# A change to a kernel

A Trainium2 kernel in raw Bass. Each change is traced through the code before it is run; then its result is given, and at the end why.

## The inputs

From the reference program:

~~~python
D_MODEL = 1024
BATCH = 1
SEQ = 512
DEPTH = 2
DEC_BATCH = 1
DEC_SEQ = 64
PAST_LEN = 128
CHUNK = 64
N_PAR_LAYERS = (DEPTH + 1) // 2
N_GM_LAYERS = DEPTH // 2
POOL_WINDOWS = (2, 4, 8, 16)
POOL_GROUPS = 4
POOL_GROUP_DIM = D_MODEL // 8
POOL_WIDTH = POOL_GROUPS * POOL_GROUP_DIM
POOL_STATE = max(POOL_WINDOWS) - 1
N_HEADS = 8
HEAD_DIM = D_MODEL // 16
N_KV_HEADS = 4
Q_PER_KV = N_HEADS // N_KV_HEADS
ATT_WIDTH = N_HEADS * HEAD_DIM
N_IDX_HEADS = 8
IDX_DIM = 64
TOPK_MAX = 256
Q_BLOCK = 128
ROPE_THETA = 500000.0
MIX_WIDTH = POOL_WIDTH + ATT_WIDTH
GM_CHUNK = 128
GM_HALF = D_MODEL
GM_GROUPS = 8
GM_GROUP_DIM = GM_HALF // GM_GROUPS
N_EXPERT_GROUPS = 4
EXPERTS_PER_GROUP = 8
N_EXPERTS = N_EXPERT_GROUPS * EXPERTS_PER_GROUP
TOPK_IN_GROUP = 2
D_EXPERT = D_MODEL // 4
MOE_BLOCK = 128
RMS_EPS = 1e-6
LN_EPS = 1e-5
kernel_name = "hybrid_pool_dsa_gmlp_hmoe_stream_step"
~~~

The reference program's inputs, by name, type and shape:

~~~text
x_prompt: float32 [1, 512, 1024]
x_sample: float32 [1, 64, 1024]
cache_k: float32 [1, 1, 128, 4, 64]
cache_v: float32 [1, 1, 128, 4, 64]
cache_idx_k: float32 [1, 1, 128, 64]
state_pool: float32 [1, 1, 15, 512]
norm_mix: float32 [2, 1024]
norm_ffn: float32 [2, 1024]
norm_final: float32 [1024]
par_w_in: float32 [1, 1024, 2120]
par_pool_w: float32 [1, 4, 128, 128]
par_pool_scale: float32 [1, 512]
par_w_out: float32 [1, 1024, 1024]
gm_w_in: float32 [1, 1024, 2048]
gm_ln_g: float32 [1, 1024]
gm_ln_b: float32 [1, 1024]
gm_ws: float32 [1, 8, 128, 128]
gm_bs: float32 [1, 8, 128]
gm_w_out: float32 [1, 1024, 1024]
moe_router_group: float32 [2, 1024, 4]
moe_router_expert: float32 [2, 1024, 32]
moe_w_gate: float32 [2, 32, 1024, 256]
moe_w_up: float32 [2, 32, 1024, 256]
moe_w_down: float32 [2, 32, 256, 1024]
~~~

## The kernel

This version passes the check below. Parts that the changes do not touch are left out, as marked.

~~~python
from contextlib import ExitStack
import numpy as np
import concourse.bass as bass
from concourse import mybir
F32 = mybir.dt.float32
F32R = mybir.dt.float32r
BF16 = mybir.dt.bfloat16
I32 = mybir.dt.int32
U32 = mybir.dt.uint32
ALU = mybir.AluOpType
ACT = mybir.ActivationFunctionType
AX = mybir.AxisListType
P = 128
D = 1024
C = D // P
TP, TS = 512, 64
T = TP + TS
PAST = 128
ROWS = [P] * (TP // P) + [TS]
T0 = [P * j for j in range(len(ROWS))]
NT = len(ROWS)
PW_ = 512
NG = 4
HIST = 15
# ... lines 25 to 27 left out
QC = QKV // 4
OQ, OK_, OV, OQI, OKI, OWI = 0, 512, 768, 1024, 1536, 1600
NE, EG, NGRP = 32, 8, 4
FE = 256
BLK = 64
PAIRS = NE * BLK // P
MAIN = NE * BLK
NOV = 18
NPB = PAIRS + NOV // 2 + 1
OOB = 1 << 15
# ... lines 38 to 42 left out
LINE = HIST + TP + HIST + TS
XP0, XS0 = HIST, HIST + TP + HIST
HALF = T // 2
SCALE = HD ** -0.5
CON = {}
# ... lines 48 to 54 stand in the diff
def constants():
    con = np.zeros((P, NCON), np.float32)
    def put(name, a):
        lo, hi = CON[name]
        con[:, lo:hi] = a
    put("ident", np.eye(P))
    half = 8
    inv = (np.float32(1.0) / (np.float32(500000.0) ** (np.arange(half, dtype=np.float32) / np.float32(half)))).astype(np.float32)
    pos = np.stack([np.arange(P) + P * j for j in range(4)] + [PAST + np.arange(P)], 1).astype(np.float32)
    ang = (pos[:, :, None] * inv[None, None, :]).astype(np.float32)
    put("cos", np.cos(ang).reshape(P, -1))
    put("sin", np.sin(ang).reshape(P, -1))
    r = np.arange(P)
    put("tri", (r[:, None] <= r[None, :]))
    put("upper", (r[:, None] < r[None, :]))
    put("ones", 1.0)
    e = np.arange(NE)
    put("iota", r)
# ... lines 73 to 83 stand in the diff
    es = ExitStack()
    with es:
        sb = lambda name, shape, dt=F32: es.enter_context(nc.sbuf_tensor(name, shape, dt))
        sem = lambda name: es.enter_context(nc.semaphore(name))
        ps = [es.enter_context(nc.psum_tensor(f"bank{i}", [P, 512], F32)) for i in range(8)]
        dram = lambda name, shape, dt=F32: nc.dram_tensor(name, shape, dt, kind="Internal").ap()
        h_rows = [dram(f"h_rows{l}", [T, D]) for l in range(2)]
        y_rows = [dram(f"y_rows{l}", [2 * T, D]) for l in range(2)]
        x = sb("x", [P, NT, D])
# ... lines 93 to 97 left out
        mid = sb("mid", [P, 7168])
        dw_at = place()
        dw = sb("dw", [P, 2, C, 512])
        gain = sb("gain", [P, D])
        con = sb("con", [P, NCON])
        wr = sb("wr", [P, C, 4 + NE])
        cbf = sb("cbf", [P, 2, P], BF16)
        pscale = sb("pscale", [P, NG])
        st = sb("st", [P, 64])
        eps = sb("eps", [P, 3])
        cell = sb("cell", [1, 6])
        tab = sb("tab", [P, NPB, 2], I32)
# ... lines 110 to 114 left out
        def c_(name, n=None):
            lo, hi = CON[name]
            v = con[:, lo:hi]
            return v.rearrange("p (a b) -> p a b", a=n) if n else v
# ... lines 119 to 136 left out
        kTs = cut(ring, NKV * (PAST + TS)).rearrange("p (a t) -> p a t", a=NKV)
# ... lines 138 to 144 left out
        ut = mid[:, 0:2 * T].rearrange("p (b n) -> p b n", b=2)
        um = mid[:, 2 * T:3 * T]
# ... lines 147 to 150 left out
        hr = mid[:, 0:2048].rearrange("p (b n) -> p b n", b=2)
        row = lambda n, j: mid[:, j * D:(j + 1) * D] if n == 4 else hr[:, j % 2, :]
        sm = mid[:, 2048:4096].rearrange("p (a n) -> p a n", a=4)
# ... lines 154 to 160 stand in the diff
        ta, tb = mid[:, 4728:4728 + LINE], mid[:, 4728 + LINE:4728 + 2 * LINE]
        pool_out = [ta[:, 0:PW_], tb[:, 0:PW_]]
        heads_in = [[R[:, j, lo + P * g:lo + P * (g + 1)] for lo in (OQI, OQ) for g in range(4)] for j in range(NT)]
        rt = mid[:, 6144:6528].rearrange("p (a n) -> p a n", a=4)
        pw = mid[:, 6528:7040].rearrange("p (g n) -> p g n", g=NG)
        sp15 = sb("sp15", [HIST, 512])
        xg = hr
        xT = mid[:, 2048:4096].rearrange("p (b c n) -> p b c n", b=2, c=C)
        yb = mid[:, 4096:6144].rearrange("p (b n) -> p b n", b=2)
        sg, hh = mid[:, 6144:6400], mid[:, 6400:6656]
        hhT = mid[:, 6656:7168].rearrange("p (b c n) -> p b c n", b=2, c=2)
        cb = ring[:, 10240:20480].rearrange("p (j k n) -> p j k n", j=NT, k=2)
        v = mid[:, 2048:7168].rearrange("p (j n) -> p j n", j=NT)
        hTf = ring[:, 0:C * T].rearrange("p (c t) -> p c t", c=C)
        rounded = lambda name, shape, at: nc.alloc_sbuf_tensor_at(name, shape, F32R, offset=at)
        hTl = rounded("hT_low", [P, C, T], ring_at)
# ... lines 177 to 181 left out
        rq = mid[:, 2048:6144]
        rat = [0]
        def rcut(n, k=None):
            w = rq[:, rat[0]:rat[0] + n]
            rat[0] += n
            return w.rearrange("p (j n) -> p j n", j=k) if k else w
        ls = rcut(NT * 36, NT)
        igp = rcut(NT * NGRP, NT)
        mg = rcut(NT, NT)
        igf = rcut(NT, NT)
        lem = rcut(NT * NE, NT)
        me = rcut(NT * 8, NT)
        ie = rcut(NT * 8, NT)
        ief = rcut(NT * 2, NT)
        oh = [rcut(NT * NE, NT) for _ in range(2)]
        mbf = rcut(NT * NE // 2).bitcast(BF16).rearrange("p (j n) -> p j n", j=NT)
        cnt = rcut(NE)
        cnti = rcut(NE).bitcast(I32)
        nov = rcut(NE)
        inc = rcut(NE)
        dlt = rcut(NE)
        slt = rcut(NT * NE, NT)
        slo = [rcut(NT * NE, NT) for _ in range(2)]
        slf = rcut(NT * 2, NT)
        gex = rcut(NT * 4, NT)
        gsm = rcut(NT * 2, NT)
        gdf = rcut(NT * 2, NT)
        ov1 = rcut(NOV * NE, NOV)
# ... lines 210 to 216 stand in the diff
        s_con, s_small, s_xl = sem("con_loaded"), sem("small_loaded"), [sem(f"x_loaded{j}") for j in range(NT)]
        s_cache, s_gain, s_wr = sem("cache_loaded"), sem("gain_loaded"), sem("router_loaded")
        s_dw, s_dwf = [sem(f"dense_loaded{b}") for b in range(2)], sem("dense_used")
# ... lines 220 to 225 stand in the diff
        s_res = sem("residual_added")
        s_pps, s_pev = sem("proj_done"), sem("proj_copied")
        s_dup, s_rope, s_tt, s_te = sem("keys_doubled"), sem("roped"), sem("heads_turned"), sem("heads_copied")
# ... lines 229 to 234 left out
        s_ops = sem("dense_out_done")
        s_lz, s_lg, s_m, s_cnt, s_slot = sem("logits_zeroed"), sem("logits"), sem("choices"), sem("counts"), sem("slots")
# ... lines 237 to 239 left out
        s_tab, s_tabc = sem("slots_inverted"), sem("slot_tab_written")
# ... lines 241 to 276 left out
        logit_bank = (ps[6], ps[4])
# ... lines 278 to 285 left out
        def _(sp):
            def dense(q):
                if q >= 2:
                    sp.wait_ge(s_dwf, q - 1)
                if q == 2:
                    src = a["par_w_in"][0, :, 0:PW_].rearrange("(p c) n -> p c n", c=C)
                elif q < 5:
                    lo = PW_ + order(q)
                    src = a["par_w_in"][0, :, lo:lo + QC].rearrange("(p c) n -> p c n", c=C)
                elif q < 7:
                    src = a["par_w_out"][0, :, (q - 5) * 512:(q - 4) * 512].rearrange("(c p) n -> p c n", c=C)
                elif q < 11:
                    lo = [1024, 1536, 0, 512][q - 7]
                    src = a["gm_w_in"][0, :, lo:lo + 512].rearrange("(p c) n -> p c n", c=C)
                else:
                    src = a["gm_w_out"][0, :, (q - 11) * 512:(q - 10) * 512].rearrange("(c p) n -> p c n", c=C)
                sp.dma_start(dw[:, q % 2, :, 0:src.shape[2]], src).then_inc(s_dw[q % 2], 16)
            def load_gain(n):
                src = [a["norm_mix"][0], a["norm_ffn"][0], a["norm_mix"][1], a["norm_ffn"][1], a["norm_final"]][n]
                if n:
                    sp.wait_ge(s_h, NT * n)
                sp.dma_start(gain[:, :], src.partition_broadcast(P)).then_inc(s_gain, 16)
# ... lines 308 to 315 stand in the diff
                        sp.dma_start(dst[:, k, i], a[w][l, bass.ds(e0 + k, 1)]
                                     .rearrange("e (p c) n -> p (e c) n", c=C)).then_inc(signal, 16)
            def downs(l, e0, dst, signal):
# ... lines 319 to 321 left out
            def store_rows(n, l, tiles=range(NT)):
                for j in tiles:
                    sp.wait_ge(s_h, NT * n + j + 1)
                    sp.dma_start(h_rows[l][T0[j]:T0[j] + ROWS[j], :], row(n, j)[0:ROWS[j], :]).then_inc(s_hst[j % 2], 16)
# ... lines 326 to 376 left out
            sp.dma_start(x[0:TS, 4, :], a["x_sample"][0]).then_inc(s_xl[4], 16)
# ... lines 378 to 398 left out
            for o, lo, w in ((2, OK_, 256), (3, OV, 256), (4, OKI, 64)):
# ... lines 400 to 402 left out
                sp.dma_start(dst, R[0:TS, 4, lo:lo + w]).then_inc(s_kvo, 16)
# ... lines 404 to 431 left out
            sp.dma_start(out[10][0, 0], v[0:TS, 4, :]).then_inc(s_gvo, 16)
# ... lines 433 to 450 left out
            for j in range(NT):
                sp.wait_ge(s_h, 4 * NT + j + 1)
                dst = out[0][0, T0[j]:T0[j] + P, :] if j < 4 else out[1][0]
                sp.dma_start(dst, row(4, j)[0:ROWS[j], :]).then_inc(s_hst[j % 2], 16)
            sp.wait_ge(s_hst[0], 16 * 9)
            sp.wait_ge(s_hst[1], 16 * 6)
# ... lines 457 to 459 left out
        def _(pool):
            done = [0]
            def link(ins):
# ... lines 463 to 469 stand in the diff
            pool.memset(line[:, :, 0:HIST], 0.0).then_inc(s_pz, 1)
            link(pool.memset(index[:, 0, 0:P], 0.0))
            pool.memset(index[0:64, 0, 64:P], FAR).then_inc(s_m0, 1)
# ... lines 473 to 475 left out
            for g in range(NG):
                src, w = line[:, g, :], 1
                for i in range(g + 1):
                    dst = (ta, tb)[i % 2]
                    w *= 2
                    link(pool.tensor_tensor(dst[:, w - 1:LINE], src[:, w - 1:LINE], src[:, w - 1 - w // 2:LINE - w // 2], ALU.add))
                    src = dst
                dst = (ta, tb)[(g + 1) % 2]
                pool.tensor_tensor(dst[:, XP0:XP0 + 16], src[:, XP0:XP0 + 16], c_("rcnt", NG)[:, g, :], ALU.mult)
                link(pool.tensor_scalar(dst[:, XP0 + 16:LINE], src[:, XP0 + 16:LINE], 1.0 / w, None, ALU.mult))
# ... lines 486 to 488 left out
            def carry(signal, to, before):
                pool.wait_ge(signal, before)
                pool.tensor_tensor(cell[:, to:to + 1], cell[:, 4:5], cell[:, 5:6], ALU.add).then_inc(signal, 1)
            def take_index(dst, l, i, n):
                pool.tensor_copy(dst, tab[:, bass.ds(i, 1), :].rearrange("p a v -> p (a v)")).then_inc(s_cry[l], 1)
# ... lines 494 to 512 left out
            def hT_low(j, written, before):
                pool.wait_ge(written, before + j + 1)
                cols = slice(T0[j], T0[j] + ROWS[j])
                pool.tensor_tensor(hTl[:, :, cols], hTf[:, :, cols], hTh[:, :, cols].bitcast(F32), ALU.subtract).then_inc(s_hl, 1)
            for l in range(2):
# ... lines 518 to 524 stand in the diff
                    gather(l, i + 2, b, 2 * i + 2, i + 1)
                    scatter(l, i, b, 2 * i + 3)
                with pool.Fori(0, PAIRS // 2 - 1) as r:
# ... lines 528 to 534 left out
                with pool.If(npairs > 0):
                    pool.tensor_tensor(cell[:, 2 * l + 1:2 * l + 2], cell[:, 4:5], cell[:, 5:6], ALU.add).then_inc(o_cry[l], 1)
                    pool.wait_ge(s_sc[l][0], 16 * PAIRS // 2)
                    pool.nop().then_inc(o_fr[l], 1)
                    with pool.Fori(0, npairs) as m:
                        pool.wait_ge(o_t[l], m + 1)
                        carry(o_cry[l], 2 * l + 1, 7 * m + 1)
                        pool.tensor_copy(gix[:, 0, :], tab[:, bass.ds(m + PAIRS + 1, 1), :].rearrange("p a v -> p (a v)")).then_inc(o_cry[l], 1)
# ... lines 543 to 547 left out
                        pool.tensor_copy(six[:, 0, :], tab[:, bass.ds(m + PAIRS, 1), :].rearrange("p a v -> p (a v)")).then_inc(o_cry[l], 1)
# ... lines 549 to 557 left out
                for b in range(2):
                    pool.wait_ge(s_sc[l][b], 16 * PAIRS // 2)
                pool.wait_ge(o_xg[l], 16)
# ... lines 561 to 567 stand in the diff
        @block.scalar
        def _(act):
            def copy(dst, src, scale=1.0):
                return act.activation(dst, src, ACT.Copy, scale=scale)
            def split(q):
                act.wait_ge(s_dw[q % 2], 16 * (q // 2 + 1))
                if q == 8:
                    act.wait_ge(s_res, 15)
                elif q > 8:
                    act.wait_ge(s_dwf, q - 1)
                for k in range(2):
                    copy(high[q - 7][:, 4 * k:4 * k + 4, :], dw[:, q % 2, 4 * k:4 * k + 4, :]).then_inc(s_hi, 1)
            def turned(j, dsts, low=None, at=None):
                low = 2 * (j % 2) if low is None else low
                at = T0[j] if at is None else at
                for dst in dsts:
                    for k in range(2):
                        ins = copy(dst[:, 4 * k:4 * k + 4, at:at + ROWS[j]],
                                   ps[low + k][:, :].rearrange("p (c t) -> p c t", c=4)[:, :, 0:ROWS[j]])
                return ins
            def square(n, j, before):
                if n == 0:
                    act.wait_ge(s_xl[j], 16)
                else:
                    act.wait_ge(s_res, before)
                act.activation(junk[0:ROWS[j], :], x[0:ROWS[j], j, :], ACT.Square, scale=D ** -0.5,
                               accum_out=st[0:ROWS[j], j:j + 1]).then_inc(s_ssq, 1)
# ... lines 595 to 616 stand in the diff
            norm(0)
            def proj_copy(q, j):
                n = UNIT["proj", q, j]
                acc = unit_bank(n)
                act.wait_ge(s_pps, n + 1)
                if ROWS[j] == P:
                    copy(R[:, j, order(q):order(q) + QC], acc[:, 0:QC]).then_inc(s_pev, 1)
                else:
                    h = QC // 2
                    copy(R[0:TS, j, order(q):order(q) + h], acc[0:TS, 0:h])
                    copy(R[0:TS, j, order(q) + h:order(q) + QC], acc[TS:P, 0:h]).then_inc(s_pev, 1)
            def heads_turned(j):
# ... lines 629 to 631 left out
                copy(qT[:, :, T0[j]:T0[j] + ROWS[j]], b0[:, :, 0:ROWS[j]], -SCALE)
                dst = kT[:, :, T0[j]:T0[j] + P] if j < 4 else kTs[:, :, PAST:PAST + TS]
                copy(dst, b1[:, :, 0:ROWS[j]]).then_inc(s_te, 1)
            for task in tasks:
                if task[0] == "proj":
                    proj_copy(task[1], task[2])
                elif task[0] == "pool":
# ... lines 639 to 642 left out
                    if m % 2 == 0:
                        copy(line[:, g, XP0:XP0 + HALF], acc[:, 0:HALF]).then_inc(s_pev, 1)
                    else:
                        copy(line[:, g, XP0 + HALF:XP0 + TP], acc[:, 0:TP - HALF])
                        copy(line[:, g, XS0:LINE], acc[:, TP - HALF:HALF]).then_inc(s_pev, 1)
                elif task[0] == "state":
# ... lines 649 to 651 left out
                    copy(pool_out[task[1]][0:HIST, :], unit_bank(n)[0:HIST, :]).then_inc(s_pev, 1)
# ... lines 653 to 664 left out
                elif task[0] == "turn":
# ... lines 666 to 672 left out
                    if i == 0:
                        copy(kiTs[:, 0:PAST], b0[:, 0, :])
                        copy(line[:, :, XS0 - HIST:XS0], ps[0][:, 128:192].rearrange("p (g n) -> p g n", g=4)[:, :, 0:HIST])
                        copy(kTs[:, :, 0:PAST], b1).then_inc(s_te, 1)
                    else:
# ... lines 678 to 680 left out
                        copy(dst, b1[:, 0, 0:ROWS[j]]).then_inc(s_te, 1)
# ... lines 682 to 689 left out
            def exp(u):
# ... lines 691 to 693 left out
                act.activation(sm[0:r, u % 4, 0:n], sm[0:r, u % 4, 0:n], ACT.Exp, bias=st[0:r, 20 + u % 4:21 + u % 4],
                               scale=-1.0, accum_out=st[0:r, 10 + u % 4:11 + u % 4]).then_inc(s_ex, 1)
            def probsT(u):
# ... lines 697 to 702 left out
                src, dst = (z.rearrange("p (c n) -> p c n", c=4) for z in (ps[u % 2][:, :], pT[:, u % 2, :]))
                if b < 4:
                    copy(dst[:, 0:b + 1, :], src[:, 0:b + 1, :]).then_inc(s_pte, 1)
                else:
                    copy(dst[:, 0, 0:TS], src[:, 0, 0:TS])
                    copy(dst[0:TS, 1, 0:TS], src[0:TS, 1, 0:TS]).then_inc(s_pte, 1)
            def heads(g):
                b, k = g // NKV, g % NKV
                act.wait_ge(s_pv, 2 * g + 2)
                copy(heads_in[b][4 + k][:, 0:ROWS[b]], ps[4][:, 0:ROWS[b]]).then_inc(s_oe, 1)
            exp(0)
            exp(1)
            for g in range(NP2):
# ... lines 716 to 725 left out
                if g >= 8:
                    j = g // 4 - 2
                    if g % 4 == 0:
                        square(1, j, 2 * j + 2)
                    elif g % 4 == 2:
                        hT_copy(1, j, 0)
# ... lines 732 to 739 stand in the diff
                act.activation(gsm[:, :, 1:2], gdf[:, :, 0:1], ACT.Exp).then_inc(s_ge, 1)
                def turned(i, b, first=False):
                    act.wait_ge(s_xt, i + 1 + PAIRS * l)
                    if not first:
                        act.wait_ge(s_gud, i - 1 + PAIRS * l)
                    for k in range(2):
                        ins = copy(xT[:, b, 4 * k:4 * k + 4, :], ps[k][:, :].rearrange("p (c t) -> p c t", c=4))
                    ins.then_inc(s_xte, 1)
                def rest(i, b, g, first=False, last=False):
# ... lines 749 to 757 left out
                    copy(yb[:, b, 512:1024], ps[7][:, :]).then_inc(s_yea, 1)
# ... lines 759 to 769 left out
                with act.If(npairs > 0):
                    with act.Fori(0, npairs) as m:
# ... lines 772 to 779 left out
                        copy(yb[:, 0, 512:1024], ps[7][:, :]).then_inc(o_y[l], 1)
# ... lines 781 to 793 left out
            def v_roots():
                act.wait_ge(s_va, NT)
                act.activation(st[:, 46:51], st[:, 37:46:2], ACT.Sqrt, bias=eps[:, 1:2]).then_inc(s_vr, 1)
# ... lines 797 to 803 left out
            def gated_high(n):
                act.wait_ge(s_gu, n + 1)
                copy(gTh[:, n, :], ut[:, n % 2, :]).then_inc(s_gth, 1)
# ... lines 807 to 821 left out
        def _(dve):
            done = [0]
            def link(ins):
                done[0] += 1
                ins.then_inc(s_dc, 1)
                dve.wait_ge(s_dc, done[0])
            def inverse_root(r, square, root, e, dst):
                link(dve.reciprocal(dst, root))
                link(dve.scalar_tensor_tensor(st[0:r, 60:61], square, e, dst, ALU.add, ALU.mult))
                link(dve.tensor_scalar(st[0:r, 60:61], st[0:r, 60:61], dst, 3.0, ALU.mult, ALU.subtract))
                link(dve.scalar_tensor_tensor(dst, st[0:r, 60:61], -0.5, dst, ALU.mult, ALU.mult))
            def norm_tile(n, j):
# ... lines 834 to 845 stand in the diff
                for j in range(NT):
                    if j + 1 < NT:
                        first(j + 1)
                    norm_tile(n, j)
            def rope(j, lo, nh, dup, dst_n):
# ... lines 851 to 853 left out
                co = cos[0:r, j, :].unsqueeze(1).to_broadcast([r, nh, 8])
                si = sin[0:r, j, :].unsqueeze(1).to_broadcast([r, nh, 8])
                t = [rt[0:r, k, 0:nh * 8].rearrange("p (h d) -> p h d", h=nh) for k in range(4)]
                dve.tensor_tensor(t[0], x1, co, ALU.mult)
                dve.tensor_tensor(t[1], x2, si, ALU.mult)
                dve.tensor_tensor(t[2], x2, co, ALU.mult)
                link(dve.tensor_tensor(t[3], x1, si, ALU.mult))
                dve.tensor_tensor(x1, t[0], t[1], ALU.subtract)
                link(dve.tensor_tensor(x2, t[2], t[3], ALU.add))
# ... lines 863 to 866 left out
            dve.tensor_copy(cbf[:, 0, :], c_("upper"))
            dve.tensor_copy(cbf[:, 1, :], c_("ones")).then_inc(s_bf, 1)
            norm(0, lambda j: None)
            dve.wait_ge(s_cache, 64)
            dve.tensor_copy(kdc[:, 0, :].rearrange("p (b n) -> p b n", b=2), kic.unsqueeze(1).to_broadcast([P, 2, HD]))
# ... lines 872 to 887 left out
            def index_add(b, lo=0, hi=NIH):
                r, n = ROWS[b], nkeys(b)
                acc = index[0:r, b, 0:n]
                for h in range(lo, hi):
# ... lines 892 to 894 left out
                    if h == 0:
                        dve.tensor_scalar(acc, rl[0:r, u % 8, 0:n], wi, None, ALU.mult).then_inc(s_ia, 1)
                    else:
                        dve.scalar_tensor_tensor(acc, rl[0:r, u % 8, 0:n], wi, acc, ALU.mult, ALU.add).then_inc(s_ia, 1)
                    dve.wait_ge(s_ia, u + 1)
            def top_k(b):
# ... lines 901 to 907 left out
                dve.tensor_scalar(acc, acc, 0.5 * (NEG_SEL + NEG_ADM), FAR, ALU.is_gt, ALU.mult).then_inc(s_mb, 1)
# ... lines 909 to 921 left out
            def masked(u):
# ... lines 923 to 931 left out
                dve.tensor_tensor_reduce(sm[0:r, u % 4, 0:n], ps[2 + u % 2][0:r, 0:n], index[0:r, b, 0:n], 1.0, 3.0e38,
                                         ALU.add, ALU.min, st[0:r, 20 + u % 4:21 + u % 4]).then_inc(s_sm, 1)
            def normed(u):
# ... lines 935 to 938 left out
                dve.tensor_scalar(sm[0:r, u % 4, 0:n], sm[0:r, u % 4, 0:n], st[0:r, 56 + u % 2:57 + u % 2], None,
                                  ALU.mult).then_inc(s_pr, 1)
            def tile_add(n):
                j, hf = n // 2, n % 2
# ... lines 943 to 946 left out
                if r == P:
                    dve.tensor_tensor(xs, xs, acc[0:r, :], ALU.add).then_inc(s_res, 1)
                else:
                    dve.tensor_tensor(xs[:, 0:256], xs[:, 0:256], acc[0:r, 0:256], ALU.add)
                    dve.tensor_tensor(xs[:, 256:512], xs[:, 256:512], acc[r:P, 0:256], ALU.add).then_inc(s_res, 1)
            masked(0)
            masked(1)
            for g in range(NP2):
# ... lines 955 to 961 left out
                elif g == 4:
# ... lines 963 to 965 left out
                elif g % 4 == 2:
                    tile_add(2 * (g // 4 - 1))
                elif g >= 8 and g % 4 == 0:
                    tile_add(2 * (g // 4 - 2) + 1)
                elif g >= 8 and g % 4 == 1:
                    norm_tile(1, g // 4 - 2)
# ... lines 972 to 978 stand in the diff
                dve.memset(ps[4][64:P, 144:180], 0.0).then_inc(s_lz, 1)
                dve.wait_ge(s_gain, 16 * (2 * k + 2))
                for n in range(2 * NT):
                    hf, j = n // NT, n % NT
                    r = ROWS[j]
# ... lines 984 to 995 stand in the diff
                link(dve.tensor_scalar(igp, lg4, 0.0, float(NGRP), ALU.is_lt, ALU.mult))
                link(dve.tensor_tensor(igp, igp, c_("iota")[:, 0:NGRP].unsqueeze(1).to_broadcast([P, NT, NGRP]), ALU.add))
                link(dve.tensor_reduce(igf, igp, AX.X, ALU.min))
                link(dve.tensor_tensor(lem, bc("egrp"), igf.to_broadcast([P, NT, NE]), ALU.not_equal))
                link(dve.scalar_tensor_tensor(lem, lem, NEG, ls[:, :, 4:36], ALU.mult, ALU.add))
# ... lines 1001 to 1008 left out
                for k in range(2):
                    ins = dve.tensor_tensor(oh[k], bc("iota"), ief[:, :, k:k + 1].to_broadcast([P, NT, NE]), ALU.is_equal)
                link(ins)
                dve.tensor_tensor(mbf, oh[0], oh[1], ALU.add).then_inc(s_m, 1)
                dve.wait_ge(s_cnt, l + 1)
                link(dve.tensor_scalar(cnti, ps[5][:, 160:192], float(BLK - 1), None, ALU.add))
                link(dve.tensor_scalar(cnti, cnti, 6, None, ALU.logical_shift_right))
                link(dve.tensor_scalar(nov, cnti, -1.0, 0.0, ALU.add, ALU.max))
                link(dve.tensor_tensor_scan(inc, c_("ones")[:, 0:NE], nov, 0.0, ALU.mult, ALU.add))
                link(dve.tensor_tensor(dlt, inc, nov, ALU.subtract))
                link(dve.tensor_scalar(dlt, dlt, float(BLK), float(MAIN - BLK), ALU.mult, ALU.add))
                link(dve.tensor_tensor(dlt, dlt, c_("base"), ALU.subtract))
                pp = ps[5][:, 0:160].rearrange("p (j n) -> p j n", j=NT)
                link(dve.scalar_tensor_tensor(slt, pp, float(BLK), dlt.unsqueeze(1).to_broadcast([P, NT, NE]), ALU.is_ge, ALU.mult))
                link(dve.tensor_tensor(slt, slt, pp, ALU.add))
                link(dve.tensor_tensor(slt, slt, bc("base"), ALU.add))
                for k in range(2):
                    ins = dve.tensor_tensor(slo[k], slt, oh[k], ALU.mult)
                link(ins)
                for k in range(2):
                    ins = dve.tensor_reduce(slf[:, :, k:k + 1], slo[k], AX.X, ALU.add)
# ... lines 1030 to 1033 left out
                link(dve.tensor_scalar(slhi[:, 0], slhi[:, 0], 7, None, ALU.logical_shift_right))
                link(dve.tensor_copy(slh, slhi))
                dve.tensor_tensor(ohl, c_("iota").unsqueeze(1).to_broadcast([P, 2 * NT, P]),
# ... lines 1037 to 1050 stand in the diff
                link(dve.tensor_copy(ov2[:, NOV:NOV + 1], inc[:, NE - 1:NE]))
                link(dve.tensor_scalar(ov2[:, NOV + 1:NOV + 2], inc[:, NE - 1:NE], 1.0, None, ALU.add))
                link(dve.tensor_copy(ovf[:, :], ov2))
                dve.tensor_scalar(ovf[:, NOV + 1:NOV + 2], ovf[:, NOV + 1:NOV + 2], 1, None, ALU.logical_shift_right).then_inc(s_ovf, 1)
                dve.wait_ge(s_ge, l + 1)
                link(dve.tensor_reduce(gdf[:, :, 0:1], gex, AX.X, ALU.add))
                link(dve.tensor_scalar(gdf[:, :, 1:2], gsm[:, :, 1:2], 1.0, None, ALU.add))
                link(dve.tensor_tensor(gdf[:, :, 0:1], gdf[:, :, 0:1], gdf[:, :, 1:2], ALU.mult))
                link(dve.reciprocal(gates[:, :, 0:1], gdf[:, :, 0:1]))
                dve.tensor_tensor(gates[:, :, 1:2], gates[:, :, 0:1], gsm[:, :, 1:2], ALU.mult).then_inc(s_gat, 1)
                dve.wait_ge(s_gat, l + 1)
            def experts(l):
                def pair(i, b, g, first=False):
# ... lines 1064 to 1066 left out
                    dve.tensor_tensor(hh, sg, ps[2 + b][:, FE:2 * FE], ALU.mult).then_inc(s_hh, 1)
# ... lines 1068 to 1082 left out
                with dve.If(npairs > 0):
                    with dve.Fori(0, npairs) as m:
                        dve.wait_ge(o_sg[l], m + 1)
                        dve.tensor_tensor(hh, sg, ps[2][:, FE:2 * FE], ALU.mult).then_inc(o_h[l], 1)
# ... lines 1087 to 1093 left out
            def combine(l, j):
# ... lines 1095 to 1098 left out
                dve.scalar_tensor_tensor(x[0:r, j, :], cb[0:r, j, 1, :], gates[0:r, j, 1:2], x[0:r, j, :],
                                         ALU.mult, ALU.add).then_inc(s_res, 1)
# ... lines 1101 to 1114 left out
            for j in range(NT):
# ... lines 1116 to 1120 left out
                dve.bn_aggr(st[0:r, 36 + 2 * j:38 + 2 * j], st[0:r, 24:36]).then_inc(s_va, 1)
                dve.wait_ge(s_va, j + 1)
                dve.scalar_tensor_tensor(v[0:r, j, :], v[0:r, j, :], st[0:r, 36 + 2 * j:37 + 2 * j], lng[0:r, :], ALU.subtract, ALU.mult).then_inc(s_vc, 1)
# ... lines 1124 to 1131 left out
            for j in range(NT):
                r = ROWS[j]
                dve.scalar_tensor_tensor(v[0:r, j, :], v[0:r, j, :], st[0:r, 51 + j:52 + j], lnb[0:r, :], ALU.mult, ALU.add).then_inc(s_ln, 1)
            def gate(n):
# ... lines 1136 to 1140 left out
                dve.tensor_tensor(um[:, 0:TP].rearrange("p (j t) -> p j t", j=4), ps[lo][:, :].rearrange("p (j t) -> p j t", j=4),
                                  gbT[:, n, :].unsqueeze(1).to_broadcast([P, 4, P]), ALU.add)
                dve.tensor_tensor(um[:, TP:T], ps[lo + 1][:, 0:TS], gbT[:, n, 0:TS], ALU.add).then_inc(s_mxe, 1)
                dve.wait_ge(s_mxe, n + 1)
                dve.wait_ge(s_gev, 2 * NT + n + 1)
                dve.tensor_tensor(ut[:, n % 2, :], ut[:, n % 2, :], um, ALU.mult).then_inc(s_gu, 1)
# ... lines 1147 to 1155 left out
        def _(pe):
            def turn(dst, src, k):
                return pe.transpose(dst, src, ident[0:k, 0:k])
            def norm_turn(n, j, low=None):
                r = ROWS[j]
                pe.wait_ge(s_h, NT * n + j + 1)
# ... lines 1162 to 1170 stand in the diff
            norm_turn(0, 1)
            def split_product(acc, q, j, hi, lo, ready=None):
                cols = slice(T0[j], T0[j] + ROWS[j])
                for c in range(C):
                    if ready is not None:
                        pe.wait_ge(ready, c + 1)
                    for n, (left, right) in enumerate(((hi, high[q - 7]), (hi, dwl[:, q % 2]), (lo, high[q - 7]))):
                        ins = pe.matmul(acc, left[:, c, cols], right[:, c, :],
                                        start=(c == 0 and n == 0), stop=(c == C - 1 and n == 2))
                return ins
            def plain_steps(bank, q, j, w, left, signal, n):
                r = ROWS[j]
                for c in range(C):
                    for k in range(1 if r == P else 2):
                        acc = bank[:, 0:w] if r == P else bank[64 * k:64 * k + 64, 0:w // 2]
                        cols = dw[:, q % 2, c, 0:w] if r == P else dw[:, q % 2, c, k * w // 2:(k + 1) * w // 2]
                        ins = pe.matmul(acc, left(c), cols, start=(c == 0), stop=(c == C - 1))
# ... lines 1188 to 1193 left out
            def proj_steps(q, j):
# ... lines 1195 to 1197 left out
                if q == 0:
                    pe.wait_ge(s_ht, j + 1)
# ... lines 1200 to 1215 left out
            for task in tasks:
# ... lines 1217 to 1236 left out
                elif task[0] == "state":
                    k, n = task[1], UNIT[task]
                    pe.wait_ge(s_pev, max(n - 3, UNIT["pool", 7] + 1))
                    for g in range(NG):
                        src = line[:, g, XP0 + TP - HIST:XP0 + TP] if k == 0 else line[:, g, LINE - HIST:LINE]
# ... lines 1242 to 1254 left out
                elif task[0] == "turn":
# ... lines 1256 to 1258 left out
                    if i == 0:
                        pe.wait_ge(s_ht, NT)
                        pe.wait_ge(s_dup, 1)
                        turn(ps[0][:, 0:P], kdc[:, 0, :], P)
                        for g in range(NG):
                            turn(ps[0][:, P + 16 * g:P + 16 * g + HIST], sp15[:, g * P:(g + 1) * P], HIST)
                            ins = turn(ps[1][:, g * P:(g + 1) * P], kdc[:, 1 + g, :], P)
                    elif i < 6:
# ... lines 1267 to 1269 left out
                        for k in range(4):
                            turn(ps[0][:, k * P:k * P + r], R[0:r, j, OQI + k * P:OQI + (k + 1) * P], r)
                        ins = turn(ps[1][:, 0:r], kdi[0:r, j % 2, :], r)
# ... lines 1273 to 1275 left out
                else:
# ... lines 1277 to 1282 left out
                    lo = 64 * (h % 2)
                    keys = kiTs if b == 4 else kiT
                    pe.matmul(ps[2 + u % 2][0:ROWS[b], 0:nkeys(b)], qiT[lo:lo + 64, h // 2, T0[b]:T0[b] + ROWS[b]],
# ... lines 1286 to 1300 stand in the diff
                if g:
                    pe.wait_ge(s_sm, 2 * g)
                else:
                    pe.wait_ge(s_ie, 4 * NIH)
                keys = kTs if b == 4 else kT
                for i in range(2):
                    lo = 64 * i
                    pe.matmul(ps[2 + i][0:ROWS[b], 0:nkeys(b)], qT[lo:lo + 64, k, T0[b]:T0[b] + ROWS[b]],
                              keys[lo:lo + 64, k, 0:nkeys(b)], start=True, stop=True).then_inc(s_s, 1)
            def chunks(b):
                if b == 4:
                    return [(P, vc[:, :]), (TS, R[0:TS, 4, OV:OV + 256])]
                return [(P, R[:, c, OV:OV + 256]) for c in range(b + 1)]
            def probs_turn(g):
# ... lines 1315 to 1319 left out
                if g >= 8 and g % 4 == 3:
                    pe.wait_ge(s_ht, NT + g // 4 - 1)
                for u in (2 * g, 2 * g + 1):
                    pe.wait_ge(s_pr, u + 1)
                    for c, (k, _) in enumerate(chunks(b)):
                        ins = turn(ps[u % 2][0:k, c * P:c * P + r], sm[0:r, u % 4, c * P:c * P + k], r)
# ... lines 1326 to 1341 left out
            def out_steps(n):
                j, hf = n // 2, n % 2
# ... lines 1344 to 1347 left out
                if n >= 2:
                    pe.wait_ge(s_res, n - 1)
# ... lines 1350 to 1362 left out
            for g in range(NP2):
# ... lines 1364 to 1372 left out
                if g >= 8 and g % 4 == 2:
                    norm_turn(1, g // 4 - 2, 0)
                elif g >= 8 and g % 4 == 3:
                    logits(0, g // 4 - 2)
            for n in (8, 9):
# ... lines 1378 to 1386 stand in the diff
                    q, r = 5 + 6 * k + hf, ROWS[j]
                    if j == 0:
                        dense_ready(q)
                    if n in (0, 2):
                        pe.wait_ge(s_gev, 2 * NT + C - 1 + n // 2)
                    if n >= 3:
                        pe.wait_ge(s_res, 15 * k + n - 2)
                    split_product(out_bank(n)[0:r, :], q, j, gTh, gTl, None if n else s_gtl).then_inc(s_ops, 1)
                    if j == NT - 1:
                        pe.wait_ge(s_ops, 10 * k + n + 1)
                        pe.nop().then_inc(s_dwf, 1)
                    if n > NT + 1:
# ... lines 1399 to 1407 stand in the diff
                for j in range(NT):
                    for i in range(j + 1):
                        k, r = ROWS[i], ROWS[j]
# ... lines 1411 to 1414 left out
                                    start=(i == 0), stop=(i == NT - 1))
                ins.then_inc(s_cnt, 1)
                pe.wait_ge(s_slot, l + 1)
# ... lines 1418 to 1424 stand in the diff
                def turn_rows(b):
                    for c in range(C):
                        ins = turn(ps[c // 4][:, (c % 4) * P:(c % 4 + 1) * P], xg[:, b, c:D:C], P)
# ... lines 1428 to 1434 left out
                def turn_hidden():
                    for c in range(2):
                        ins = turn(ps[4][:, c * P:(c + 1) * P], hh[:, c:FE:2], P)
                    return ins
                def down(b, w):
                    for c in range(2):
                        for hf in range(2):
                            for k in range(2):
                                ins = pe.matmul(ps[6 + hf][64 * k:64 * k + 64, :], hhT[:, b, c, 64 * k:64 * k + 64],
                                                w[:, k, c, hf * 512:hf * 512 + 512], start=(c == 0), stop=(c == 1))
# ... lines 1445 to 1496 left out
            route(0)
            experts(0)
            norm_turn(2, 0)
# ... lines 1500 to 1506 stand in the diff
            def gm_in(n):
                q, j = 7 + n // NT, n % NT
# ... lines 1509 to 1519 left out
            def u_in(n):
                q, cols = 9 + n // 4, slice(n % 4 * P, (n % 4 + 1) * P)
# ... lines 1522 to 1524 left out
                for c in range(C):
                    for i, (w, rows) in enumerate(((high[q - 7], hTh), (dwl[:, q % 2], hTh), (high[q - 7], hTl))):
                        for k in range(2):
                            ins = pe.matmul(ps[u_bank(n) + k][:, 0:HALF], w[:, c, cols], rows[:, c, k * HALF:(k + 1) * HALF],
# ... lines 1529 to 1576 left out
~~~

## The check

Each version is built for the chip and then run in the instruction-level simulator with its race detector on. The run must end, and the outputs must be finite and agree with the reference within bounds. A version can fail by a data race, a semaphore race, a deadlock, NaN or inf, wrong values, a read of memory that it has not written, or a refusal by the build. The simulator fills memory that was never written with NaN and refuses most reads of bytes that still belong to an earlier tile. The race detector takes semaphore waits and drains, with what follows from them, as order. Queue order serves between TensorE's matmuls and transposes, except in the row-tile case below; on another engine it does not order a compute instruction's write after an earlier compute instruction's read, whatever the distance. It also counts as data races, when nothing orders them, two engines on one PSUM bank and 32-partition quadrant, reads included; two matmuls from different row tiles of one tiling mode into one bank and quadrant; and two Pool instructions in which different Q7 cores both read or both write the same 16 partitions, the cores being counted from each operand's start partition. A wait on an engine's compute instruction covers its earlier compute instructions. Most reads of SBUF or PSUM bytes last written under another tensor's name are refused, padding included.

## Change 1, to the kernel above

~~~diff
--- before.py
+++ after.py
@@ -48,7 +48,7 @@
 _at = 0
 for _name, _w in [("ident", P), ("cos", NT * 8), ("sin", NT * 8), ("tri", P), ("upper", P), ("ones", P),
                   ("iota", P), ("egrp", NE), ("base", NE), ("rcnt", NG * 16),
-                  ("parts", 8 * NT)]:
+                  ("parts", 4 * NT)]:
     CON[_name] = (_at, _at + _w)
     _at += _w
 NCON = _at
@@ -73,11 +73,10 @@
     put("egrp", e // EG)
     put("base", e * BLK)
     put("rcnt", np.concatenate([1.0 / np.minimum(np.arange(16) + 1, 2 << g) for g in range(NG)]))
-    parts = np.zeros((P, 2, NT, 2, 2), np.float32)
+    parts = np.zeros((P, 2, NT, 2), np.float32)
     for j in range(NT):
         for k in range(2):
-            parts[:, 0, j, k, 0], parts[:, 1, j, k, 0] = T0[j] - OOB, r
-            parts[:, 0, j, k, 1], parts[:, 1, j, k, 1] = 2 * T0[j] - OOB, 2 * r + k
+            parts[:, 0, j, k], parts[:, 1, j, k] = 2 * T0[j] - OOB, 2 * r + k
     put("parts", parts.reshape(P, -1))
     return con
 def build(nc, a, out):
@@ -154,7 +153,8 @@
         pT = mid[:, 4096:5120].rearrange("p (a n) -> p a n", a=2)
         kd = mid[:, 5120:6144].rearrange("p (b a n) -> p b a n", b=2, a=4)
         hTn = mid[:, 5120:6144].rearrange("p (c t) -> p c t", c=C)
-        junk = mid[:, 6144:7168]
+        junk = mid[:, 6144:6656].bitcast(BF16)
+        hT4 = mid[:, 6656:7168].rearrange("p (c t) -> p c t", c=C)
         ckr = mid[:, 2048:2304]
         dT = mid[:, 0:4 * T].rearrange("p (g t) -> p g t", g=NG)
         line = mid[:, 2304:2304 + NG * LINE].rearrange("p (g t) -> p g t", g=NG)
@@ -210,7 +210,7 @@
         ov2 = rcut(NOV + 2)
         ohl = rcut(NT * P).bitcast(BF16).rearrange("p (a n) -> p a n", a=2 * NT)
         ohh = rcut(2 * NT * NPB, 2 * NT)
-        sval = rcut(4 * NT * NPB).bitcast(BF16).rearrange("p (h a q v) -> p h a q v", h=2, a=2 * NT, q=NPB)
+        sval = rcut(2 * NT * NPB).bitcast(BF16).rearrange("p (h a q) -> p h a q", h=2, a=2 * NT)
         slh = rcut(2 * 2 * NT).rearrange("p (h a) -> p h a", h=2)
         slhi = rcut(2 * 2 * NT).bitcast(I32).rearrange("p (h a) -> p h a", h=2)
         assert rat[0] <= 4096
@@ -220,6 +220,8 @@
         s_pwl, s_gml = sem("pool_w_loaded"), sem("gmlp_small_loaded")
         s_ssq, s_h, s_tp, s_ht = sem("squares"), sem("rows_normed"), sem("rows_turned"), sem("hT_written")
         s_eps = sem("eps_set")
+        s_gx, s_rt4, s_rc4 = sem("last_rows_by_gain"), sem("last_rows_turned"), sem("last_rows_copied")
+        TURNS = (0, NT, 2 * NT - 1, 3 * NT - 1)
         s_hi, s_lo, s_hl = sem("weights_high"), sem("weights_low"), sem("hT_low_written")
         s_rs, s_va, s_vr, s_vc = sem("rstd"), sem("v_stats"), sem("v_rstd"), sem("v_centred")
         s_hst = [sem(f"rows_stored{b}") for b in range(2)]
@@ -308,8 +310,8 @@
             def load_router(l):
                 if l:
                     sp.wait_ge(s_lg, 1)
-                sp.dma_start(wr[:, :, 0:4], a["moe_router_group"][l].rearrange("(p c) n -> p c n", c=C)).then_inc(s_wr, 16)
-                sp.dma_start(wr[:, :, 4:36], a["moe_router_expert"][l].rearrange("(p c) n -> p c n", c=C)).then_inc(s_wr, 16)
+                sp.dma_start(wr[:, :, 0:4], a["moe_router_group"][l].rearrange("(c p) n -> p c n", c=C)).then_inc(s_wr, 16)
+                sp.dma_start(wr[:, :, 4:36], a["moe_router_expert"][l].rearrange("(c p) n -> p c n", c=C)).then_inc(s_wr, 16)
             def gate_ups(l, e0, dst, signal, ks=(0, 1)):
                 for k in ks:
                     for i, w in enumerate(("moe_w_gate", "moe_w_up")):
@@ -463,7 +465,7 @@
                 done[0] += 1
                 ins.then_inc(s_pc, 1)
                 pool.wait_ge(s_pc, done[0])
-            pool.memset(st[:, 36:46], 1.0).then_inc(s_eps, 1)
+            pool.memset(st[:, 18:46], 1.0).then_inc(s_eps, 1)
             pool.memset(eps[:, 0:1], 1e-6).then_inc(s_eps, 1)
             pool.memset(eps[:, 1:2], 1e-5).then_inc(s_eps, 1)
             link(pool.memset(cell[:, :], 0.0))
@@ -518,7 +520,8 @@
                 pool.wait_ge(s_tabc, l + 1)
                 for b in range(2):
                     pool.wait_ge(s_hst[b], 16 * ((3 - b) * (l + 1)))
-                pool.wait_ge(s_tp, NT * (2 * l + 2))
+                pool.wait_ge(s_tp, (2 * NT - 1) * (l + 1))
+                pool.wait_ge(s_rt4, 2 * (l + 1))
                 gather(l, 0, 0, 0)
                 gather(l, 1, 1, 1)
                 def step(i, b):
@@ -561,7 +564,7 @@
                 pool.nop().then_inc(s_moe[l], 1)
                 if l == 0:
                     for j in range(NT):
-                        hT_low(j, s_ht, 2 * NT)
+                        hT_low(j, s_ht, TURNS[2])
                     pool.wait_ge(s_lo, 2)
                     for q in range(8, 13):
                         weights_low(q)
@@ -595,22 +598,29 @@
                 act.wait_ge(s_ssq, NT * n + j + 1)
                 act.activation(st[0:ROWS[j], 5 + j:6 + j], st[0:ROWS[j], j:j + 1], ACT.Sqrt, bias=eps[0:ROWS[j], 0:1]).then_inc(s_rs, 1)
             def hT_copy(n, j, low=None):
-                act.wait_ge(s_tp, NT * n + j + 1)
+                act.wait_ge(s_tp, TURNS[n] + j + 1)
                 if n in (1, 3):
                     turned(j, (hTn,), low, 0).then_inc(s_ht, 1)
                 else:
                     turned(j, (hTh, hTf) if n == 2 else (hT,), low).then_inc(s_ht, 1)
+            def last_copy(l, hf):
+                act.wait_ge(s_rt4, 2 * l + hf + 1)
+                copy(hT4[:, 4 * hf:4 * hf + 4, :], ps[hf][:, :].rearrange("p (c t) -> p c t", c=4)[:, :, 0:TS]).then_inc(s_rc4, 1)
             def norm(n):
                 before = lambda j: [0, 10, 15, 25, 30][n] - NT + j + 1
                 ahead = n % 2 == 0
                 if ahead:
                     square(n, 0, before(0))
                 for j in range(NT):
+                    if n == 3 and j == NT - 1:
+                        last_copy(1, 0)
                     if not ahead:
                         square(n, j, before(j))
                     elif j + 1 < NT:
                         square(n, j + 1, before(j + 1))
-                    if n < 4:
+                    if n == 3 and j == NT - 1:
+                        last_copy(1, 1)
+                    elif n < 4:
                         hT_copy(n, j)
             act.wait_ge(s_eps, 3)
             act.activation(eps[:, 2:3], eps[:, 0:1], ACT.Sqrt)
@@ -732,8 +742,9 @@
             act.activation(eps[:, 2:3], eps[:, 0:1], ACT.Sqrt)
             square(1, 3, 8)
             hT_copy(1, 3, 2)
+            last_copy(0, 0)
             square(1, 4, 10)
-            hT_copy(1, 4, 0)
+            last_copy(0, 1)
             def experts(l):
                 act.wait_ge(s_nrm4, l + 1)
                 act.activation(gex[:, :, :], ls[:, :, 0:4], ACT.Exp)
@@ -834,12 +845,24 @@
                 r = ROWS[j]
                 dve.wait_ge(s_rs, NT * n + j + 1)
                 inverse_root(r, st[0:r, j:j + 1], st[0:r, 5 + j:6 + j], 1e-6, st[0:r, 14 + j:15 + j])
+                if n in (1, 3) and j == NT - 1:
+                    dve.wait_ge(s_gx, n + 1)
+                    dve.wait_ge(s_rt4, n + 1)
+                    dve.tensor_scalar(row(n, j)[0:r, :], row(n, j)[0:r, :], st[0:r, 14 + j:15 + j], None, ALU.mult).then_inc(s_h, 1)
+                    return
                 if j >= 2 and n < 4:
-                    dve.wait_ge(s_tp, NT * n + j - 1)
+                    dve.wait_ge(s_tp, TURNS[n] + j - 1)
                 if j >= 2 and n in (1, 3):
                     dve.wait_ge(s_hst[j % 2], 16 * ((3 - j % 2) * (n // 2) + j // 2))
                 dve.scalar_tensor_tensor(row(n, j)[0:r, :], x[0:r, j, :], st[0:r, 14 + j:15 + j], gain[0:r, :],
                                          ALU.mult, ALU.mult).then_inc(s_h, 1)
+            def last_by_gain(n, hf):
+                cols = slice(hf * 512, hf * 512 + 512)
+                if hf == 0:
+                    dve.wait_ge(s_tp, TURNS[n] + 3)
+                    dve.wait_ge(s_hst[0], 16 * (3 * (n // 2) + 2))
+                dve.wait_ge(s_res, (9 + hf, 20 + 5 * hf)[n // 2])
+                dve.tensor_tensor(row(n, 4)[0:TS, cols], x[0:TS, 4, cols], gain[0:TS, cols], ALU.mult).then_inc(s_gx, 1)
             def norm(n, first):
                 first(0)
                 dve.wait_ge(s_gain, 16 * (n + 1))
@@ -972,7 +995,9 @@
             tile_add(7)
             norm_tile(1, 3)
             tile_add(8)
+            last_by_gain(1, 0)
             tile_add(9)
+            last_by_gain(1, 1)
             norm_tile(1, 4)
             def dense_out(k):
                 dve.wait_ge(s_gev, 2 * NT + C)
@@ -984,12 +1009,17 @@
                     dve.wait_ge(s_ops, 10 * k + n + 1)
                     xs = x[0:r, j, hf * 512:hf * 512 + 512]
                     dve.tensor_tensor(xs, xs, out_bank(n)[0:r, :], ALU.add).then_inc(s_res, 1)
+                    if n == 2 * NT - 1:
+                        last_by_gain(3, 1)
                     if hf:
                         norm_tile(2 * k + 1, j)
+                    if n == 2 * NT - 2:
+                        last_by_gain(3, 0)
             def route(l):
                 bc = lambda name: c_(name)[:, 0:NE].unsqueeze(1).to_broadcast([P, NT, NE])
                 dve.wait_ge(s_lg, l + 1)
-                link(dve.tensor_copy(ls, logit_bank[l][:, 0:180].rearrange("p (j n) -> p j n", j=NT)))
+                dve.tensor_copy(ls[:, 0:4, :], logit_bank[l][:, 0:144].rearrange("p (j n) -> p j n", j=4))
+                link(dve.tensor_scalar(ls[:, 4, :], logit_bank[l][:, 144:180], st[:, 18:19], None, ALU.mult))
                 lg4 = ls[:, :, 0:NGRP]
                 link(dve.tensor_reduce(mg, lg4, AX.X, ALU.max))
                 link(dve.tensor_tensor(lg4, lg4, mg.to_broadcast([P, NT, NGRP]), ALU.subtract))
@@ -1037,14 +1067,13 @@
                                   slh[:, 1].unsqueeze(2).to_broadcast([P, 2 * NT, P]), ALU.is_equal)
                 link(dve.tensor_tensor(ohh, c_("iota")[:, 0:NPB].unsqueeze(1).to_broadcast([P, 2 * NT, NPB]),
                                        slh[:, 0].unsqueeze(2).to_broadcast([P, 2 * NT, NPB]), ALU.is_equal))
-                parts = c_("parts", 2).rearrange("p h (a v) -> p h a v", v=2)
+                parts = c_("parts", 2)
                 for h in range(2):
-                    for k in range(2):
-                        ins = dve.tensor_tensor(sval[:, h, :, :, k], ohh, parts[:, h, :, k:k + 1].to_broadcast([P, 2 * NT, NPB]), ALU.mult)
+                    ins = dve.tensor_tensor(sval[:, h], ohh, parts[:, h].unsqueeze(2).to_broadcast([P, 2 * NT, NPB]), ALU.mult)
                 ins.then_inc(s_slot, 1)
                 dve.wait_ge(s_tab, l + 1)
-                dve.tensor_scalar(tab[:, :, :], ps[5][:, 192:192 + 2 * NPB].rearrange("p (q v) -> p q v", v=2), float(OOB), None,
-                                  ALU.add).then_inc(s_tabc, 1)
+                link(dve.tensor_scalar(tab[:, :, 1], ps[5][:, 192:192 + NPB], float(OOB), None, ALU.add))
+                dve.tensor_scalar(tab[:, :, 0], tab[:, :, 1], 1, None, ALU.logical_shift_right).then_inc(s_tabc, 1)
                 link(dve.tensor_tensor(ov1, c_("iota")[:, 0:NOV].unsqueeze(2).to_broadcast([P, NOV, NE]), inc.unsqueeze(1).to_broadcast([P, NOV, NE]), ALU.is_ge))
                 link(dve.tensor_reduce(ov2[:, 0:NOV].unsqueeze(2), ov1, AX.X, ALU.add))
                 link(dve.tensor_scalar(ov2[:, 0:NOV], ov2[:, 0:NOV], float(NE - 1), None, ALU.min))
@@ -1162,9 +1191,10 @@
                 if low is None:
                     low = 2 * (j % 2)
                     if j >= 2:
-                        pe.wait_ge(s_ht, NT * n + j - 1)
+                        pe.wait_ge(s_ht, TURNS[n] + j - 1)
                 for c in range(C):
-                    ins = turn(ps[low + c // 4][:, (c % 4) * P:(c % 4) * P + r], row(n, j)[0:r, c:D:C], r)
+                    src = row(n, j)[0:r, c * P:(c + 1) * P] if n in (1, 3) else row(n, j)[0:r, c:D:C]
+                    ins = turn(ps[low + c // 4][:, (c % 4) * P:(c % 4) * P + r], src, r)
                 ins.then_inc(s_tp, 1)
             pe.wait_ge(s_con, 16)
             norm_turn(0, 0)
@@ -1286,15 +1316,32 @@
                               keys[lo:lo + 64, 0:nkeys(b)], start=True, stop=True).then_inc(s_is, 1)
             def logits(l, i):
                 r = ROWS[i]
-                pe.wait_ge(s_ht, NT * (2 * l + 1) + i + 1)
+                pe.wait_ge(s_ht, TURNS[2 * l + 1] + i + 1)
                 if i == 0:
                     pe.wait_ge(s_wr, 32 * (l + 1))
                     pe.wait_ge(s_lz, l + 1)
                 for c in range(C):
-                    ins = pe.matmul(logit_bank[l][0:r, 36 * i:36 * i + 36], hTn[:, c, 0:r], wr[:, c, :],
-                                    start=(c == 0), stop=(c == C - 1))
-                if i == NT - 1:
+                    pe.matmul(logit_bank[l][0:r, 36 * i:36 * i + 36], hTn[:, c, 0:r], wr[:, c, :],
+                              start=(c == 0), stop=(c == C - 1))
+            def last_turn(l, hf):
+                pe.wait_ge(s_gx, 2 * l + hf + 1)
+                if hf == 0:
+                    pe.wait_ge(s_ht, TURNS[2 * l + 1] + 3)
+                for c in range(4):
+                    ins = turn(ps[hf][:, c * P:c * P + TS], row(2 * l + 1, 4)[0:TS, (4 * hf + c) * P:(4 * hf + c + 1) * P], TS)
+                ins.then_inc(s_rt4, 1)
+            def last_logits(l, hf):
+                pe.wait_ge(s_rc4, 2 * l + hf + 1)
+                for c in range(4 * hf, 4 * hf + 4):
+                    ins = pe.matmul(logit_bank[l][0:TS, 144:180], hT4[:, c, :], wr[:, c, :], start=(c == 0), stop=(c == C - 1))
+                if hf:
                     ins.then_inc(s_lg, 1)
+            def last_tiles(l):
+                last_turn(l, 0)
+                logits(l, 3)
+                last_turn(l, 1)
+                last_logits(l, 0)
+                last_logits(l, 1)
             def scores(g):
                 b, k = g // NKV, g % NKV
                 pe.wait_ge(s_te, 7 + b)
@@ -1378,9 +1425,7 @@
                 for _ in out_steps(n):
                     pass
             norm_turn(1, 3, 2)
-            logits(0, 3)
-            norm_turn(1, 4, 0)
-            logits(0, 4)
+            last_tiles(0)
             def dense_out(k):
                 for n in range(2 * NT):
                     hf, j = n // NT, n % NT
@@ -1399,9 +1444,7 @@
                         logits(k, j - 2)
                     if n > NT:
                         norm_turn(2 * k + 1, j - 1)
-                logits(k, NT - 2)
-                norm_turn(2 * k + 1, NT - 1)
-                logits(k, NT - 1)
+                last_tiles(k)
             def route(l):
                 pe.wait_ge(s_m, l + 1)
                 pe.wait_ge(s_bf, 1)
@@ -1418,7 +1461,7 @@
                 for i in range(2 * NT):
                     for h in range(2):
                         r = ROWS[i // 2]
-                        ins = pe.matmul(ps[5][:, 192:192 + 2 * NPB], ohl[0:r, i, :], sval[0:r, h, i].rearrange("p q v -> p (q v)"),
+                        ins = pe.matmul(ps[5][:, 192:192 + NPB], ohl[0:r, i, :], sval[0:r, h, i],
                                         start=(i == 0 and h == 0), stop=(i == 2 * NT - 1 and h == 1))
                 ins.then_inc(s_tab, 1)
             def experts(l):
@@ -1500,7 +1543,7 @@
             norm_turn(2, 1)
             def ws_turn():
                 pe.wait_ge(s_gml, 48)
-                pe.wait_ge(s_ht, 3 * NT)
+                pe.wait_ge(s_ht, TURNS[3])
                 for g in range(8):
                     ins = turn(ps[g // 4][:, (g % 4) * P:(g % 4 + 1) * P], wsr[:, g, :], P)
                 ins.then_inc(s_wst, 1)
~~~

### Trace

1. Hunks in order.
 - `CON["parts"]` shrinks to 4*NT = 20 columns; `parts` becomes [P,2,NT,2].
 - `junk` becomes a bf16 view of mid[6144:6656]; new `hT4` is mid[6656:7168], (c t) = 8×64.
 - `sval` is halved.
 - New semaphores s_gx, s_rt4, s_rc4, and `TURNS` = (0,5,9,14).
 - Router rows load as "(c p)".
 - Pool memsets st[:,18:46] instead of 36:46.
 - Gather waits become s_tp 9(l+1) and s_rt4 2(l+1); `hT_low` base becomes TURNS[2].
 - ACT: TURNS in `hT_copy`, new `last_copy`, `norm(3)` and the layer-0 tail reordered.
 - DVE: last-tile branch in `norm_tile`, new `last_by_gain`, split `ls` read, `sval` and `tab` rewritten.
 - PE: `norm_turn` sources, `logits`, `last_turn`, `last_logits`, `last_tiles`, a table matmul of NPB columns, `ws_turn` wait.

2. Table values. NPB = 16+9+1 = 26. `sval` takes 2*5*26 = 260 words = 520 bf16 = 2×10×26, which matches (h a q). Are the parts exact in bf16? 2*T0[j]-OOB is 256*j-32768, a multiple of 256 of at most 128 steps; 2r+k is at most 255. Both fit in eight bits, and PSUM sums them in fp32. Column 1 becomes 2*token+k. Column 0, `tab[:, :, 1]` shifted right by 1, gives the token. An empty slot gives 32768 and 16384; 16384 is still above T = 576 and 2T, so a bounds check on either would skip it. The gather body is left out. The first write is linked before the shift reads it, and s_tabc sits on the second, so Pool's wait covers both.

3. Shapes here. `parts[:, h].unsqueeze(2)` is [P,10,1] broadcast to [P,10,26], like `ohh`. PE's rhs `sval[0:r, h, i]` is [r,26], its output ps[5][:,192:218]. slh and slhi move down 260 words, and the `rat` assertion only gains room. rq reaches into hTn (mid 5120 on), but DVE writes there only after s_lg, whose matmul follows every hTn read on PE.

4. Counting s_tp and s_ht. Norm 0 gives 5 each, norm 1 gives 4 (tiles 0–3), norm 2 gives 5, norm 3 gives 4: bases 0,5,9,14, end 18. `norm_turn(1,3,2)` brings s_tp to 9, Pool's layer-0 wait; layer 1 wants 18. `probs_turn` retains `NT + g // 4 - 1`: for g = 19 that is 8, tiles 0–2 of norm 1, correct. `ws_turn` waits 14, all of norm 2. Some s_ht or s_tp waits may stand in left-out lines; no printed old constant disagrees.

5. s_gx, s_rt4, s_rc4. Each rises by 2 per layer. `norm_tile` waits n+1: 2 for n=1, 4 for n=3. `last_turn` waits 2l+hf+1 and `last_copy` the same. s_h still rises five times per norm, since the branch increments before its return, so store and `load_gain` counts hold.

6. Does layer 0 deadlock? DVE: `tile_add(8)`, `last_by_gain(1,0)` waits s_tp 8 (turn of tile 2, done at g=18), s_hst[0] 32 (tiles 0 and 2 stored), s_res 9. Then `tile_add(9)`, whose product PE issues before `norm_turn(1,3,2)`. PE: last_turn 0 (s_gx 1, s_ht 8), logits 3 (s_ht 9 from ACT's `hT_copy(1, 3, 2)`), last_turn 1 (s_gx 2). ACT: last_copy 0 (s_rt4 1), square of tile 4 (s_res 10), last_copy 1. `norm_tile(1,4)` needs s_rs 10 from that square and s_rt4 2. No cycle.

7. Layer 1. s_res is 15 before `dense_out`; n=4 yields 20 and n=9 yields 25, matching `20 + 5 * hf`. At n=8 DVE waits s_tp 17, which is PE's `norm_turn(3,2)` in PE's own n=8 body; that needs s_h of tile 2, given at DVE's n=7, and s_ht 15. PE's n=9 product waits s_res 22, already met. s_hst[0] wants 16*5: three stores in layer 0 and tiles 0, 2 in layer 1. ACT at j=4 does last_copy(1,0), square, last_copy(1,1), and `norm_tile(3,4)` waits for both engines. It moves.

8. Row slot races. row(1,4) is hr slot 0, last held by tile 2; s_tp and s_hst close its overwrite. The in-place `tensor_scalar` waits s_gx for its own input and s_rt4 for PE's reads. SP stores only after s_h, hence the scaled row. Gather into slot 0 waits s_hst[0] and s_rt4.

9. PSUM. Could `last_turn(0,0)` write ps[0] while ACT still reads probabilities of u=38 there? s_gx 1 follows `tile_add(8)`, whose tile-4 product rests on attention output for g=19, hence on the copied probabilities. Tile 2's rows in ps[0..1] are closed by s_ht 8, in layer 1 by 17. `last_turn(l,1)` uses ps[1] while ACT reads ps[0]: different banks. In the logit bank, tile 3's group ends before `last_logits` starts with `start` at c=0, so no open sum is cleared. Output bank numbers are left out; `logits(0,3)` already overlapped tile_add(8) and (9), which speaks for ps[6] apart from them.

10. hT4 and junk. Formerly junk spanned 6144:7168 and ACT wrote it from square(1,0) and square(3,0) on. hT4's bytes are now written later by the same ACT, behind the same waits, so earlier users (pw, v tile 4, its DMA out) stay ordered. hhT later overwrites hT4 after s_nrm4, downstream of s_lg. junk holds 1024 bf16, enough for D; its accumulator goes to fp32 st, and the Trainium skill's ScalarE activation tables page says the accumulator adds fp32 results, so the square sum keeps its precision.

11. Layout agreement. For n=1,3 `src = row[..., c*P:(c+1)*P]` puts feature c*128+p at hTn[p,c]; wr from "(c p)" has the same feature there, and so has hT4 through (4*hf+c)*P. h_rows remains in natural order, so expert turns with c:D:C are unaffected. load_router(1) still waits s_lg 1, now on the final last_logits matmul.

12. Scaling. Tile 4's logits are sum(x·gain·W), multiplied by st[:,18:19]. Rows 0–63 hold rstd from column 14+4, linked. Rows 64–127: who writes them? Pool's memset to 1.0, and every printed later write of column 18 stops at 0:64. The bank's upper rows were zeroed by DVE behind s_lz, so they stay 0. Does that wider memset race? ACT waits s_eps 3 before norm(0), and DVE's first write of column 18 follows s_rs. One PSUM input with an SBUF pointer scalar is legal. Cast back, rstd factoring changes only rounding.

13. Weighing. No printed line leaves a race, a cycle or a wrong number. The riskiest access is the in-place scaling of row(n,4), closed by `dve.wait_ge(s_rt4, n + 1)`. The remaining risk is an old s_ht or s_tp count, or use of column 18, in unseen lines. The forecast is a pass.

Verdict before the run: it passes the check (chance of passing: 80 in 100).

### Result

The version passed the check. It also gave the right result on a Trainium2 chip.

## Why change 1 passed

A near version failed with a data race:

~~~text
RaceCondition: Single-core race (core 0)
READ(x) without proper synchronization with prior op WRITE(x) which is DVE instruction #439, but this READ is only synchronized with DVE instructions through #437.
Prior Instruction I-2895 : DVE TensorTensor wait:S[dense_out_done]>=9 out=[dt.float32@x_set+4096:[[5120, 64], [1, 256]]] in=[dt.float32@x_set+4096:[[5120, 64], [1, 256]], dt.float32@bank7_set:[[512, 64], [1, 256]]] op=AluOpType.add 
[cut]
~~~

From that version to this one:

~~~diff
--- before.py
+++ after.py
@@ -862,4 +862,5 @@
                     dve.wait_ge(s_tp, TURNS[n] + 3)
                     dve.wait_ge(s_hst[0], 16 * (3 * (n // 2) + 2))
+                dve.wait_ge(s_res, (9 + hf, 20 + 5 * hf)[n // 2])
                 dve.tensor_tensor(row(n, 4)[0:TS, cols], x[0:TS, 4, cols], gain[0:TS, cols], ALU.mult).then_inc(s_gx, 1)
             def norm(n, first):
~~~

The likeliest break is a VectorE read straight after a VectorE write. `tile_add(8)` adds into `x[0:64, 4, 0:512]` in two instructions, and `last_by_gain(1, 0)` reads those columns next. Queue order does not make that read safe. The Trainium skill's page on VectorE perf modes says the DRAIN does not make a same-engine read-after-write safe, and it records stale tails on trn2.

The line that holds it is `dve.wait_ge(s_res, (9 + hf, 20 + 5 * hf)[n // 2])`. `tile_add(0)` to `tile_add(8)` bring `s_res` to 9. The ninth increment is on the second half-add, and the check lets a wait on an engine's compute instruction cover its earlier compute instructions, so both halves are covered.

The near version lacks only that line. Its message names I-2895, an add into `x_set+4096` of 64 rows by 256 columns from bank7: the first of the two adds in `tile_add(8)`, columns 0 to 255 of tile 4. The reader is cut; likely it is the multiply in `last_by_gain(1, 0)`.

Value 10 does the same after `tile_add(9)`, and 25 after the add at `n == 2 * NT - 1` in layer 1. Value 20 is likely already met, because the linked instructions of `norm_tile(3, 3)` stand between.

The trace in hindsight. Step 6 came nearest: it put `last_by_gain(1,0)` behind s_res 9, and step 7 counted 20 and 25. Both used the numbers to rule out a deadlock. No step asked whether VectorE may read x just after writing it, and step 13 ranked the scaling of row(n,4) as riskiest, so the near version's hazard was closed without being seen. Step 4's remaining counts, step 9's bank numbers and step 12's zeroed upper rows in layer 0 rest partly on left-out lines. The pass settles them for the check: no old s_tp or s_ht count broke it, and no bank conflict was found. The message shows bank7 for the first half of tile 4. The near version on a chip is not run.

To carry over. When a change adds a VectorE instruction that reads what the preceding VectorE instruction wrote, look for a semaphore wait between them, and count that its value covers the last part of the write.
